# A change to a kernel

A Trainium2 kernel in Tile. Each change is traced through the code before it is run; then its result is given, and at the end why.

## The inputs

From the reference program:

~~~python
D_MODEL = 1024
BATCH = 1
SEQ = 256
DEPTH = 2
CHUNK = 64
D_MIX = D_MODEL
GM_WIDTH = D_MIX // 2
GM_HEADS = 8
GM_HEAD_DIM = GM_WIDTH // GM_HEADS
GM_BLOCK = 128
SB_WIDTH = D_MIX - GM_WIDTH
SB_HEADS = 8
SB_HEAD_DIM = SB_WIDTH // SB_HEADS
SB_BLOCK = 128
IN_COLS = 2 * GM_WIDTH + 3 * SB_WIDTH
PEER_HEADS = 8
PEER_QUERY_DIM = 256
PEER_HALF = PEER_QUERY_DIM // 2
N_KEYS = 128
N_EXPERTS = N_KEYS * N_KEYS
PEER_TOPK = 16
PEER_BLOCK = 128
ADA_SCALE = 0.5
EPS = 1e-6
RMS_EPS = 1e-6
SSD_WIDTH = D_MODEL
SSD_HEAD_DIM = 64
SSD_HEADS = SSD_WIDTH // SSD_HEAD_DIM
SSD_GROUPS = 2
SSD_HEADS_PER_GROUP = SSD_HEADS // SSD_GROUPS
SSD_STATE = 64
SSD_CONV = 4
SSD_CHUNK = 128
SSD_CONV_DIM = SSD_WIDTH + 2 * SSD_GROUPS * SSD_STATE
GLA_HEADS = 8
GLA_VALUE_WIDTH = D_MODEL
GLA_KEY_WIDTH = D_MODEL // 2
GLA_HEAD_K = GLA_KEY_WIDTH // GLA_HEADS
GLA_HEAD_V = GLA_VALUE_WIDTH // GLA_HEADS
GLA_GATE_RANK = 16
GLA_GATE_NORMALIZER = 16.0
GLA_CHUNK = 64
MOBA_HEADS = 16
def setup_inputs(seed=0):
    out = dict(first_inputs(seed))
    for name, value in second_inputs(seed + 1).items():
        if name != "x":
            out[name + "_2"] = value
    return out
def setup_inputs(seed=0):
    import zlib
    import numpy as np
    out = dict(_drawn_inputs(seed))
    spreads = {}
    factors = {'gm_vnorm': 3.579,
     'even_conv_b_2': 4.148,
     'even_ssd_norm_2': 4.938,
     'even_gate_b_2': 3.888,
     'even_gla_norm_2': 7.871,
     'odd_norm_2': 8.0,
     'final_norm_2': 2.736}
    for name, (base, spread) in spreads.items():
        noise = np.random.default_rng([zlib.crc32(name.encode()), seed]).standard_normal(out[name].shape)
        drawn = base * np.exp(spread * noise) if base else spread * noise
        out[name] = jnp.asarray(drawn.astype(out[name].dtype))
    for name, factor in factors.items():
        out[name] = (out[name] * factor).astype(out[name].dtype)
    return out
~~~

## The kernel

This version passes the check below. Parts that the changes do not touch are left out, as marked.

~~~python
from contextlib import ExitStack, nullcontext
import concourse.bass as bass
import concourse.tile as tile
from concourse import mybir
from concourse._compat import with_exitstack
from concourse.masks import make_identity
F32 = mybir.dt.float32
F32R = mybir.dt.float32r
BF16 = mybir.dt.bfloat16
F16 = mybir.dt.float16
I32 = mybir.dt.int32
U32 = mybir.dt.uint32
# ... lines 13 to 17 left out
S = 256
# ... lines 19 to 40 left out
def kernel_body(ctx: ExitStack, tc: tile.TileContext, x, cols, ada_w, w_in, gm_wt, gm_vnorm, w_out,
# ... lines 42 to 44 left out
    ve, se, pe, gp, sy = nc.vector, nc.scalar, nc.tensor, nc.gpsimd, nc.sync
    cst = ctx.enter_context(tc.tile_pool(name="cst", bufs=1))
    strm = ctx.enter_context(tc.tile_pool(name="strm", bufs=3))
# ... lines 48 to 72 left out
    sy.dma_start(col, cols)
    for t in range(T):
        sy.dma_start(X[:, t, :], x[t * 128:t * 128 + 128, :])
# ... lines 76 to 119 left out
        else:
            ve.tensor_tensor_reduce(junk, src, src, 1.0, 0.0, ALU.mult, ALU.add, dst)
    def split(raw, n, pool=None, tags=("hi", "lo"), bufs=None):
        pool = pool or strm
        kw = dict(bufs=bufs) if bufs else {}
        return split_to(pool.tile([128, n], F32R, name="hi", tag=tags[0], **kw),
                        pool.tile([128, n], F32R, name="lo", tag=tags[1], **kw), raw)
    def split_to(hi, lo, raw):
        se.activation(hi, raw, AF.Copy)
        tt(lo, raw, hi.bitcast(F32), ALU.subtract)
        return hi, lo
    def load(ap, shape=(128, 1024)):
        raw = strm.tile([128, 1024], F32, name="raw", tag="raw", bufs=3)
        v = raw
        if len(shape) == 3:
            v = raw.rearrange("p (a b) -> p a b", a=shape[1])
        sy.dma_start(v, ap)
        return raw
    def ht_tiles(pool=None, name="hT", nk=K8):
        pool = pool or htp
        return (pool.tile([128, nk, S], F32R, name=name + "_hi", tag=name + "_hi"),
                pool.tile([128, nk, S], F32R, name=name + "_lo", tag=name + "_lo"))
    def transposed(rows, gain, hl, k0=0, n=K8, name="tp"):
        hi, lo = hl
        for kk in range(n // 2):
            ps = bank(name)
            for j in range(2):
                k = 2 * kk + j
                for t in range(T):
                    pe.transpose(ps[:, j * S + t * 128:j * S + t * 128 + 128], rows[t][:, k * 128:k * 128 + 128], ident)
            if gain is None:
                d = slice(k0 + 2 * kk, k0 + 2 * kk + 2)
                se.activation(hi[:, d].rearrange("p a b -> p (a b)"), ps, AF.Copy)
                tt(lo[:, d].rearrange("p a b -> p (a b)"), ps, hi[:, d].rearrange("p a b -> p (a b)").bitcast(F32), ALU.subtract)
                continue
            for j in range(2):
                k = 2 * kk + j
                se.activation(hi[:, k0 + k, :], ps[:, j * S:j * S + S], AF.Copy, scale=gain[:, k:k + 1])
            for j in range(2):
                k = 2 * kk + j
                ve.scalar_tensor_tensor(lo[:, k0 + k, :], ps[:, j * S:j * S + S], gain[:, k:k + 1],
                                        hi[:, k0 + k, :].bitcast(F32), ALU.mult, ALU.subtract)
        return hl
    sums = cst.tile([128, T, 2, 8], F32, name="sums")
    parts = [[None, 0, None] for _ in range(T)]
    def x_sumsq(t, src, junk, q=0, mult=1.0 / D, eps=EPS):
        prev, n, cell = parts[t]
        if cell is not None:
            p = sml.tile([128, 1], F32, name="part", tag="ss")
            ts(p, cell[0], cell[1], prev, ALU.mult, ALU.add)
            prev = p
        dst = sums[:, t, q, n:n + 1]
        se.activation(junk, src, AF.Square, accum_out=dst)
        parts[t] = [eps if prev is None else prev, n + 1, (dst, mult)]
    def x_rstd(t, make=rsqrt):
        prev, _, (cell, mult) = parts[t]
        parts[t] = [None, 0, None]
        return make(cell, 1, mult, prev)
    def scaled(src, r):
        xn = strm.tile([128, D], F32, name="xn", tag="raw", bufs=3)
        for hf in range(2):
            c = slice(hf * 512, hf * 512 + 512)
            ts(xn[:, c], src[:, c], r, None, ALU.mult)
        return xn
    def turned(xn, at):
        for k in range(K8):
            pe.transpose(at(k), xn[:, k * 128:k * 128 + 128], ident)
    def mm_cols(dst, hT, w, c0, k, first, last):
        (hh, hl), (wh, wl) = hT, w
        pe.matmul(dst, lhsT=wh[:, c0:c0 + 128], rhs=hh[:, k, :], start=first, stop=False, skip_group_check=True)
        pe.matmul(dst, lhsT=wh[:, c0:c0 + 128], rhs=hl[:, k, :], start=False, stop=False, skip_group_check=True)
        pe.matmul(dst, lhsT=wl[:, c0:c0 + 128], rhs=hh[:, k, :], start=False, stop=last, skip_group_check=True)
    def mm_rows(dsts, hT, w, t, k, first, last, n=512):
        (hh, hl), (wh, wl) = hT, w
        a, b = hh[:, k, t * 128:t * 128 + 128], hl[:, k, t * 128:t * 128 + 128]
        mk = dict(skip_group_check=True)
        for g, d in enumerate(dsts):
            pe.matmul(d, lhsT=a, rhs=wh[:, g * n:g * n + n], start=first, stop=False, **mk)
            pe.matmul(d, lhsT=a, rhs=wl[:, g * n:g * n + n], start=False, stop=False, **mk)
        for g, d in enumerate(dsts):
# ... lines 200 to 211 stand in the diff
            else:
                raw = load(src)
            if k == 0:
                st[g] = acc(g)
                ts(st[g], raw, cact[:, 0:1], None, ALU.mult)
                return
            for c in [slice(0, 512), slice(512, 1024)] if halved else [slice(0, 1024)]:
                ve.scalar_tensor_tensor(st[g][:, c], raw[:, c], cact[:, k:k + 1], st[g][:, c], ALU.mult, ALU.add)
        def fin(g):
            ps = bank("ta" if g in late_groups else name)
            for j in range(8):
                pe.matmul(ps[:, j:j + 1], lhsT=st[g][:, j * 128:j * 128 + 128], rhs=ones, start=True, stop=True)
            store = lambda: tt(MOD[l][:, g * 8:g * 8 + 8], ps[:, 0:8], C("ada_b", l * 48 + g * 8, 8), ALU.add)
            if g in late_groups:
                return store
            store()
        for g in groups:
            for k in range(8):
                tasks.append(lambda g=g, k=k: part(g, k))
            (late if g in late_groups else tasks).append(lambda g=g: fin(g))
        return tasks
    def bcast_rows(dst, colv, scale=1.0):
        for hf in range(2):
            ps = bank("bc")
            for j in range(4):
                k = hf * 4 + j
                pe.matmul(ps[:, j * 128:j * 128 + 128], lhsT=colv[:, k:k + 1].to_broadcast([128, 128]), rhs=ident,
                          start=True, stop=True)
            ts(dst[:, hf * 512:hf * 512 + 512], ps, scale, None, ALU.mult)
    def gain1(l, g, norm, name):
        a = sml.tile([128, 8], F32, name=name, tag="gain1")
        ve.scalar_tensor_tensor(a, MOD[l][:, g * 8:g * 8 + 8], 1.0, C(norm, l * 8, 8), ALU.add, ALU.mult)
        return a
    def add_gated(acc, G, t, c, scr):
        n = c.stop - c.start
        tmp = scr.tile([128, 512], F32, name="gt", tag="gt", bufs=2)[:, :n]
        tt(tmp, acc, G[:, c], ALU.mult)
        tt(X[:, t, c], X[:, t, c], tmp, ALU.add)
        x_sumsq(t, X[:, t, c], tmp)
    bgq = []
    def fill(n=1):
        for _ in range(min(n, len(bgq))):
            with tc.issue_after(cur["free"].ins) if len(bgq) <= 2 and "free" in cur else nullcontext():
                bgq.pop(0)()
    def out_proj(acc, yT, w, k0, k1):
        for k in range(k0, k1):
            fill()
            hl = split(load(w[k * 128:k * 128 + 128, :]), 1024)
            for t in range(T):
                mm_rows([acc[t, 0], acc[t, 1]], yT, hl, t, k % 8, k == 0, False)
    def finish(held, epilogue, then, mid=()):
        E = mybir.EngineType
        with tc.manual_schedule(engines={E.PE, E.DVE, E.Activation}):
            n = len(held)
            half = [slice(0, 512), slice(512, 1024)]
            def products(t, hf, a, b):
                for i in range(a, b):
                    held[i](t, half[hf], i == n - 1)
            for hf in range(2):
                products(0, hf, 0, n)
                epilogue(0, half[hf])
            xn0 = then.rows(0)
            products(1, 0, 0, n)
            epilogue(1, half[0])
            products(1, 1, 0, max(0, n - 2))
            then.prepare(0)
            then.turn(xn0, 0)
            then.hi(0)
            products(1, 1, max(0, n - 2), n)
            epilogue(1, half[1])
            then.lo(0, 0)
            xn1 = then.rows(1)
            then.early(0)
            for f in [f() for f in mid]:
                f()
            then.prepare(1)
            then.lo(0, 1)
            then.turn(xn1, 1)
            then.hi(1)
            then.early(1)
# ... lines 292 to 294 left out
    class Norm:
# ... lines 296 to 307 left out
        def turn(self, xn, t):
            if t == 0:
                self.banks = [bank("tp") for _ in range(2 if self.apart else 4)]
            elif self.apart:
# ... lines 312 to 326 left out
        def lo(self, t, q):
# ... lines 328 to 334 left out
            for i in range(0, len(p), n):
                w = self.scr.tile([128, 512], F32, name="hfull", tag="hfull", bufs=1)
                for j, (k, src, c) in enumerate(p[i:i + n]):
# ... lines 338 to 367 left out
    class NextBlock(Norm):
        def __init__(self, scr, gain, lead):
            super().__init__(scr, gain, None, False, lead)
            self.w = scr.tile([128, D], F32, name="fn")
            sy.dma_start(self.w, row("final_norm").to_broadcast([128, D]))
# ... lines 373 to 418 left out
    def proj_cols(hT, src, lead=0):
# ... lines 420 to 423 left out
        for k in range(K8):
# ... lines 425 to 433 left out
            if k == lead - 1:
                for i, wh in enumerate(ws):
# ... lines 436 to 438 left out
    class Lead:
        def __init__(self, hT, ws, name, nb):
            self.hT, self.ws, self.name, self.nb, self.acc = hT, ws, name, nb, {}
        def parts(self, t):
            if t not in self.acc:
                self.acc[t] = [bank(self.name) for _ in range(self.nb)]
            return [(k, wh, wl, g, d) for k, wh, wl in self.ws for g, d in enumerate(self.acc[t])]
# ... lines 446 to 457 left out
    def lead_rows(src, n=3):
        ws = [(k,) + whole(src)(k) for k in range(n)]
        return lambda hT: Lead(hT, ws, "pw", 2)
    def lead_half(src, n=3):
# ... lines 462 to 481 left out
    def mixer(l, hT, then):
        with ExitStack() as es:
            scr = es.enter_context(tc.tile_pool(name=f"mx{l}", bufs=1))
            late = []
            if l == 0:
                ring = [scr.tile([128, 1024], F32, name=f"ada_raw{i}") for i in range(2)]
                ada_acc = lambda g: scr.tile([128, 1024], F32, name="ada_acc", tag="ada_acc", bufs=2)
                more = [scr.tile([128, n, 1024], F32, name="more", tag=tag) for n, tag in ((3, "aT"), (2, "Y"))]
                first_norm(scr, hT, ada_acc, ring + [m[:, i, :] for m in more for i in range(m.shape[1])])
                bgq.extend(ada_tasks(0, (2, 4, 3), ada_acc, ring, late=late, late_groups=(4, 3), halved=True))
# ... lines 492 to 511 left out
            sy.dma_start(wt, gm_wt[l])
            ve.memset(wt[64:128, :, 0:64], 0.0)
            sy.dma_start(vgn, gm_vnorm[l:l + 1, :].to_broadcast([128, 512]))
# ... lines 515 to 602 left out
            nxt = then(scr)
            ahead(whole(peer_wq[l, :, 0:1024]))
            finish(held, lambda t, c: add_gated(within(acc, t, c), G, t, c, scr), nxt, late)
    def first_norm(scr, hT, acc, ring):
# ... lines 607 to 609 left out
        tasks = ada_tasks(0, (1, 0), acc, ring, "ta")
        src = paired(w_in[0, :, 512:1024])
        with tc.manual_schedule(engines={E.PE, E.DVE, E.Activation}):
            tasks[0]()
            for t in range(T):
                x_sumsq(t, X[:, t, :], strm.tile([128, 1024], F32, name="junk", tag="raw", bufs=3))
            r = rsqrt(sums[:, :, 0, 0], T, 1.0 / D)
            for t in range(T):
                parts[t] = [None, 0, None]
                xn = strm.tile([128, D], F32, name="xn", tag="raw", bufs=3)
# ... lines 620 to 641 left out
    def peer(l, hT, then):
        with ExitStack() as es:
            scr = es.enter_context(tc.tile_pool(name=f"pr{l}", bufs=1))
            NY = 60
            Y = scr.tile([128, NY, S], F32, name="Wy", tag="Wy")
            W = scr.tile([128, 128 - NY, S], F32, name="Wx")
            row = lambda b: Y[:, b, :] if b < NY else W[:, b - NY, :]
            SC = [W[:, 52 + 8 * t:60 + 8 * t, :].rearrange("p a (b c) -> p (a b) c", c=128) for t in range(T)]
            qT = W[:, 36:52, :]
# ... lines 651 to 654 left out
            KT = W[:, 35, :].rearrange("p (a b) -> p a b", a=2)
            sy.dma_start(KT, peer_kt[l])
# ... lines 657 to 661 left out
            tk = Scr(W, 20)
            st = {}
# ... lines 664 to 682 left out
            def t_alloc(t):
                st[t] = dict(v=tk.tile([128, 16, 16], F32, name=f"v16{t}"), i=tk.tile([128, 16, 16], U32, name=f"i16{t}"),
# ... lines 685 to 689 left out
            def half(t, hh):
                if hh == 0:
                    t_alloc(t)
                s = st[t]
                top16([(s["v"][:, h, :], s["i"][:, h, :], SC[t][:, h, :]) for h in (hh, hh + 1)], 128, "s2a")
            def cands(t):
                s = st[t]
# ... lines 697 to 702 left out
            def final(t, h):
                s = st[t]
                top16([(s["tv"][:, i, :], s["tp"][:, i, :], s["cand"][:, i, :]) for i in (h, h + 1)], 64, "s2b")
            def pos(t):
                s = st[t]
# ... lines 708 to 713 left out
                for n, (p0, d) in enumerate(((16, 8), (40, 4), (56, 3))):
# ... lines 715 to 719 left out
            def lookup(t, g):
                s = st[t]
# ... lines 722 to 735 left out
            def shifted(t):
                s = st[t]
                e = s["e"] = tk.tile([128, 8, 16], F32, name=f"sm_e{t}")
                tt(e, s["tv"], s["tv"][:, :, 0:1].to_broadcast([128, 8, 16]), ALU.subtract)
            def soft(t):
                s = st[t]
# ... lines 742 to 747 left out
            def to_pairs(t):
                s = st[t]
                ps = two_banks("tr")[:, 0, :]
                for n, src in enumerate((s["ii"][:, 0], s["ii"][:, 1], s["e"])):
# ... lines 752 to 759 left out
            for t in range(T):
# ... lines 761 to 767 left out
                tasks.append((0.0, lambda t=t: after.append(lambda: se.activation(st[t]["e"], st[t]["e"], AF.Exp))))
# ... lines 769 to 776 left out
                L = scr.tile(shape, F16, name="L", tag="L", bufs=GL)
                it = iota2.rearrange("p (o i) q -> p o i q", o=1).to_broadcast(shape)
                tok = lambda a: a[:, p0:p0 + NG].rearrange("p (g o q) -> p g o q", o=1, q=2).to_broadcast(shape)
                tt(B, it, tok(i2T), ALU.is_equal)
                tt(L, it, tok(i1T), ALU.is_equal)
                tt(A, L, tok(gH), ALU.mult)
                tt(L, L, tok(gL), ALU.mult)
                return A, B, L
            def g_matmuls(p0, A, B, L):
                ps = two_banks("gg")
                for side in (A, L):
                    for n in range(NG):
                        a, q = divmod(n, 4)
                        pe.matmul(ps[:, a, q * 128:q * 128 + 128], lhsT=B[:, n // 2, :, n % 2], rhs=side[:, n // 2, :, n % 2],
                                  start=side is A and q == 0, stop=side is L, skip_group_check=True)
                return ps
            def g_store(p0, ps, nb):
                g3 = ps.rearrange("p g (q i) -> p (g q) i", q=4)
                for todo in (False, True):
                    for a, b0, b1 in ((Y, 0, NY), (W, NY, 128)):
                        wv, gv = a[:, :, p0:p0 + NG].rearrange("p i q -> p q i"), g3[:, :, b0:b1]
                        n = max(0, min(nb, b1) - b0)
                        if todo and n:
                            tt(wv[:, :, :n], gv[:, :, :n], wv[:, :, :n], ALU.mult)
                        if not todo and n < b1 - b0:
                            se.activation(wv[:, :, n:], gv[:, :, n:], AF.Copy)
            total = sum(w for w, _ in tasks) + 4 * 6.0
            spent = 0.0
            TK, GE = 54, 124
            ready, after, later = [], [], []
            st["groups"] = st["stored"] = 0
            def u_split(b):
                if b < 128:
                    ready.append(split(load(peer_ut[l, b]), 1024))
            def u_block(b):
                w = ready.pop(0)
                ps = bank("up")
                for k in range(K8):
                    mm_cols(ps[:, 0:256], hT, w, k * 128, k, k == 0, k == 7)
                P = st["stored"]
                if P:
                    se.activation(ps[:, :P], ps[:, :P], AF.Gelu_apprx_tanh)
                    later.append(lambda: tt(row(b)[:, :P], ps[:, :P], row(b)[:, :P], ALU.mult))
                if P < S:
                    se.activation(row(b)[:, P:], ps[:, P:256], AF.Gelu_apprx_tanh)
            def group(b):
                p0 = st["groups"]
                st["groups"] += NG
                abl = g_onehots(p0)
                def matmuls():
                    banks = g_matmuls(p0, *abl)
                    def store():
                        g_store(p0, banks, st["block"])
                        st["stored"] += NG
                    later.append(store)
                after.append(lambda: after.append(matmuls))
            small_banks(True)
            for t in range(T):
                for b in range(2):
                    scores(t, b)
            with tc.manual_schedule(engines={mybir.EngineType.PE, mybir.EngineType.DVE, mybir.EngineType.Activation}):
                for b in range(2):
                    u_split(b)
                for b in range(129):
                    st["block"] = b
                    u_split(b + 2)
                    now, later = later, []
                    for f in now:
                        f()
                    if b == 128:
                        break
                    now, after = after, []
                    while tasks and spent < (b + 1) * total / TK:
                        spent += tasks[0][0]
                        tasks.pop(0)[1]()
                    if b > TK and st["groups"] < S and st["groups"] < (b + 1 - TK) * S / (GE - TK):
                        group(b)
                    u_block(b)
                    for f in now:
                        f()
# ... lines 857 to 868 stand in the diff
                d = within(acc, t, s)
                mk = dict(skip_group_check=True)
                pe.matmul(d, lhsT=a, rhs=vh[:, s], start=first, stop=False, **mk)
                pe.matmul(d, lhsT=a, rhs=vl[:, s], start=False, stop=False, **mk)
                pe.matmul(d, lhsT=c, rhs=vh[:, s], start=False, stop=last, **mk)
            NH = 6
            sc2 = Scr(W, 32)
            G = sc2.tile([128, D], F32, name="G2")
            held, keep = [], None
            order = list(range(NY, NY + 32)) + list(range(NY)) + list(range(NY + 32, 128))
            hold = [100 + 4 * i for i in range(NH)]
            for i, b in enumerate(order):
                if v_fill and i >= 34:
                    for f in v_fill[(i - 34) * len(v_fill) // 88:(i - 33) * len(v_fill) // 88]:
                        f()
                raw = load(peer_v[l, b * 128:b * 128 + 128, :])
                if i not in hold:
                    vw = (split(raw, 1024), split(row(b), 256, scr, ("A", "B"), bufs=2))
                    for t in range(T):
                        for hf in range(2):
                            v_part(t, slice(hf * 512, hf * 512 + 512), vw, i == 0, False)
                else:
                    if keep is None:
                        keep = scr.tile([128, NH, 2560], F32R, name="keep", tag="Wy")
                    k = keep[:, len(held), :]
                    vw = (split_to(k[:, 0:1024], k[:, 1024:2048], raw), split_to(k[:, 2048:2304], k[:, 2304:2560], row(b)))
                    held.append(lambda t, c, last, vw=vw: v_part(t, c, vw, False, last))
                if i == 112:
                    bcast_rows(G, MOD[l][:, 40:48], 1.0 / GSCALE)
            nxt = then(sc2)
            finish(held, lambda t, c: nxt.add(within(acc, t, c), G, t, c, sc2), nxt)
    class Scr:
        def __init__(self, W, at):
            self.W, self.at, self.got = W, at, {}
        def tile(self, shape, dt, name=None, tag=None, bufs=1):
            n = 1
            for s in shape[1:]:
                n *= s
            words = n // 2 if dt == F16 else n
            r = -(-words // S)
            key = tag or name
            if key not in self.got:
                self.got[key] = [self.at, 0, bufs]
                self.at += r * bufs
            at, i, bufs = self.got[key]
            self.got[key][1] = (i + 1) % bufs
            v = self.W[:, at + i * r:at + i * r + r, :].rearrange("p a b -> p (a b)")[:, :words]
            if dt != F32:
                v = v.bitcast(dt)
            if len(shape) == 3:
                v = v.rearrange("p (a b) -> p a b", a=shape[1])
            elif len(shape) == 4:
                v = v.rearrange("p (a b c) -> p a b c", a=shape[1], b=shape[2])
            return v
    def row(name):
        o, w = ROWS[name]
        return rows[0:1, o:o + w]
    def bc(ap, shape):
        return ap.rearrange("p (a b) -> p a b", b=1).to_broadcast(shape)
    def final_norm(dst, gain, scr, name):
        g = scr.tile([128, D], F32, name=name)
        sy.dma_start(g, row(gain).to_broadcast([128, D]))
        for t in range(T):
            ve.scalar_tensor_tensor(dst[:, t, :], X[:, t, :], x_rstd(t), g, ALU.mult, ALU.mult)
    def softplus_parts(dst, v, scr, name):
        se.activation(dst, v, AF.Abs)
        se.activation(dst, dst, AF.Exp, scale=-1.0)
        se.activation(dst, dst, AF.Ln, bias=1.0)
    def add_plain(acc, t, c, scr, w=None, y=None):
        n = c.stop - c.start
        tt(X[:, t, c], acc, X[:, t, c], ALU.add)
        if w is None:
            x_sumsq(t, X[:, t, c], scr.tile([128, 512], F32, name="gt", tag="gt", bufs=2)[:, :n])
            return
        x_sumsq(t, X[:, t, c], scr.tile([128, 512], F32, name="gt", tag="gt", bufs=2)[:, :n])
        tt(y[:, c], X[:, t, c], w[:, c], ALU.mult)
    class Output(NoNorm):
        def __init__(self, scr):
            self.w, self.y = scr.tile([128, D], F32, name="fn_2"), scr.tile([128, T, D], F32, name="y")
            sy.dma_start(self.w, row("final_norm_2").to_broadcast([128, D]))
        def rows(self, t):
            if t == 0:
                return
            rs = [x_rstd(t, rsqrt_steps) for t in range(T)]
            for fs in zip(*(steps for _, steps in rs)):
                for f in fs:
                    f()
            for t in range(T):
                for hf in range(2):
                    c = slice(hf * 512, hf * 512 + 512)
                    y = self.y[:, t, c]
                    if hf:
                        se.activation(y, y, AF.Copy, scale=rs[t][0])
                    else:
                        ts(y, y, rs[t][0], None, ALU.mult)
                    sy.dma_start(out[0, t * 128:t * 128 + 128, c], y)
    def even(hT, then):
        with ExitStack() as es:
            scr = es.enter_context(tc.tile_pool(name="ev", bufs=1))
            sws = scr.tile([128, 256], F32, name="sws")
            sy.dma_start(sws.rearrange("p (k c) -> p k c", k=8), even_ws.rearrange("(k p) c -> p k c", p=128))
# ... lines 970 to 993 left out
            for i, n in enumerate(("dt_bias", "a_log", "d_skip")):
                sy.dma_start(hrow[:, i, :], row(n).to_broadcast([128, 16]))
            w2 = scr.tile([33, 512], F32, name="w2")
            gp.memset(w2, 0.0)
            sy.dma_start(w2[0:16, :], gate_w2)
            sy.dma_start(w2[32:33, :], row("gate_b"))
# ... lines 1000 to 1208 left out
            for n in range(3):
                s_n = scr.tile([128, 4, 256], F32, name=f"st{n}", tag=("M00", "M01", "M10")[n])
# ... lines 1211 to 1267 left out
            nxt = then(scr)
            finish(held, lambda t, c: add_plain(within(acc, t, c), t, c, scr), nxt)
# ... lines 1270 to 1429 left out
def layout(inputs):
# ... lines 1431 to 1443 left out
    return {
        "x": g["x"][0], "cols": cols, "ada_w": g["ada_w"], "w_in": g["w_in"],
# ... lines 1446 to 1457 left out
def kernel(**inputs):
# ... lines 1459 to 1469 left out
    for i, (shape, dtype) in enumerate(_OUTS):
# ... lines 1471 to 1476 left out
~~~

## The check

Each version is built for the chip and then run in the instruction-level simulator with its race detector on. The run must end, and the outputs must be finite and agree with the reference within bounds. A version can fail by a data race, a semaphore race, a deadlock, NaN or inf, wrong values, a read of memory that it has not written, or a refusal by the build. The simulator fills memory that was never written with NaN and refuses most reads of bytes that still belong to an earlier tile. Tile gives a tile its slot at its first write; tiles of one tag take their slots in the order in which the code first writes them, while other ready work may be reordered; a deadlock over slots is found when the kernel is built.

## Change 1, to the kernel above

~~~diff
--- before.py
+++ after.py
@@ -200,12 +200,27 @@
             pe.matmul(d, lhsT=b, rhs=wh[:, g * n:g * n + n], start=False, stop=last, **mk)
     cur = {}
     MOD = [cst.tile([128, 48], F32, name=f"mod{l}") for l in range(2)]
-    def ada_tasks(l, groups, acc, ring=None, name="ada", late=None, late_groups=(), halved=False):
+    def ada_source(l, g, k):
+        return ada_w[l, k * 128:k * 128 + 128, g * 1024:(g + 1) * 1024]
+    def ada_fetched(order, ring, depth):
+        st = {"issued": 0, "used": 0}
+        def nxt(l, g, k):
+            while st["issued"] < min(st["used"] + depth + 1, len(order)):
+                n = st["issued"]
+                sy.dma_start(ring[n % len(ring)], ada_source(*order[n]))
+                st["issued"] += 1
+            raw = ring[st["used"] % len(ring)]
+            st["used"] += 1
+            return raw
+        return nxt
+    def ada_tasks(l, groups, acc, ring=None, name="ada", late=None, late_groups=(), halved=False, fetched=None):
         tasks = []
         st = {"n": 0}
         def part(g, k):
-            src = ada_w[l, k * 128:k * 128 + 128, g * 1024:(g + 1) * 1024]
-            if ring:
+            src = ada_source(l, g, k)
+            if fetched:
+                raw = fetched(l, g, k)
+            elif ring:
                 raw = ring[st["n"] % len(ring)]
                 st["n"] += 1
                 sy.dma_start(raw, src)
@@ -857,12 +872,12 @@
             small_banks(False)
             fill(99)
             acc = out_banks()
-            v_fill = []
-            if l == 0:
-                flat = lambda a: a.rearrange("p a b -> p (a b)")
-                ring = [flat(W[:, 24 + 4 * i:28 + 4 * i, :]) for i in range(2)]
-                acc_of = lambda g: flat(W[:, 4 * g:4 * g + 4, :])
-                v_fill = ada_tasks(0, (5,), acc_of, ring) + ada_tasks(1, (1, 0, 2, 4, 3, 5), acc_of, ring)
+            flat = lambda a: a.rearrange("p a b -> p (a b)")
+            ring = [flat(W[:, 8 + 4 * i:12 + 4 * i, :]) for i in range(6)]
+            groups = [(0, 5)] + [(1, g) for g in (1, 0, 2, 4, 3)] if l == 0 else [(1, 5)]
+            fetched = ada_fetched([(a, g, k) for a, g in groups for k in range(8)], ring, 3)
+            acc_of = lambda n: lambda g: flat(W[:, 4 * (n % 2):4 * (n % 2) + 4, :])
+            v_fill = [f for n, (a, g) in enumerate(groups) for f in ada_tasks(a, (g,), acc_of(n), fetched=fetched)]
             def v_part(t, s, vw, first, last):
                 (vh, vl), (wh, wl) = vw
                 a, c = wh[:, t * 128:t * 128 + 128], wl[:, t * 128:t * 128 + 128]
~~~

### Trace

**Step 1. The hunks.**
- Hunk 1a: `ada_source` names the DRAM slice of `ada_w`, with the same indices as the removed `src` line.
- Hunk 1b: `ada_fetched(order, ring, depth)` issues loads ahead on the `sy` queue into `ring[n % len(ring)]` and returns the oldest unused slot.
- Hunk 1c: `ada_tasks` gains `fetched`, and `part` takes its `raw` from it.
- Hunk 2a: inside `peer`, the ring grows from two slots (W rows 24..31) to six (W rows 8..31). Accumulators move from rows `4*g` to two alternating places, rows 0..3 and 4..7.
- Hunk 2b: the group list changes. Layer 0 gets (0,5) and (1,1), (1,0), (1,2), (1,4), (1,3). Layer 1 now gets (1,5), where it had no tasks before. The buffer at stake is `MOD[1][:, 40:48]`.

**Step 2. Ring and accumulator rows.** The ring line is `W[:, 8 + 4 * i:12 + 4 * i, :]` for i in 0..5. Slot 0 is rows 8..11 and slot 5 is rows 28..31. The accumulators hold rows 0..7, so nothing overlaps. `sc2 = Scr(W, 32)` starts at row 32, so `G2` (1024 words, 4 rows) is rows 32..35.

Are rows 0..31 still holding expert weights when the fill starts? `order` begins with `range(NY, NY + 32)`, which is b = 60..91, or W rows 0..31, read at i = 0..31. The fill waits for `i >= 34`. All those reads precede the new writes in program order on the same tile W, and Tile adds the write-after-read waits. A `[128, 4, 256]` slice flattens to 1024 fp32, matching the DRAM slice `[128, 1024]`. The overlap suspicion goes away.

**Step 3. The prefetch counters.** With depth 3 and layer 0 the order has 48 entries.
- First call: used = 0, so issue while issued < min(4, 48). Slots 0..3 are loaded, slot 0 is returned, used = 1.
- Second call: issue up to 5, so load 4 goes to slot 4. Slot 1 is returned.
- Fourth call (used = 3): issue up to 7, so load 6 goes to slot 0, whose reader was the first call's part. That reader was already traced, so Tile orders load 6 after it.
- Last call (used = 47): the limit is 48, already reached. It returns slot 47 % 6 = 5, loaded by load 47.

Does the order of use equal `order`? Both come from `groups` outermost and k = 0..7 inside, and `tasks` appends the parts in that order with `fin` after them. They match, so each `raw` holds its own (l, g, k).

**Step 4. Alternating accumulators.** `acc_of(n)` closes over n by argument, so there is no late binding. Group n and group n+2 share rows. Group n's `fin` reads `st[g]` as `lhsT` before group n+2's k = 0 `ts` writes it, in program order inside W. The `st` dictionary is per `ada_tasks` call. The operands are fp32 in SBUF with the same engines as before.

**Step 5. When layer 0's tasks run.** There are 6 × 9 = 54 tasks. At iteration i the tasks run up to `(i - 33) * 54 // 88`. The `fin` of (0,5) is task index 8, so it needs a bound of 9: at i - 33 = 15, 15 × 54 = 810, and 810 // 88 = 9. That is i = 48, before `if i == 112: bcast_rows(G, MOD[l][:, 40:48], ...)`. Layer 0's gate is ready. All 54 are done at i = 121, before layer 1 starts.

**Step 6. When layer 1's tasks run.** For l = 1, `groups` is `[(1, 5)]`, giving 8 parts and one `fin`: 9 tasks. The same slicing spreads nine tasks over 88 iterations:
- i = 42: 9 × 9 = 81, 81 // 88 = 0, nothing.
- i = 43: 90 // 88 = 1, so task 0 (k = 0) runs.
- i = 111: 78 × 9 = 702, 702 // 88 = 7, so tasks 0..6 have run.
- i = 112: 79 × 9 = 711, 711 // 88 = 8, so task 7 (k = 7) runs.
- i = 120: 87 × 9 = 783, 783 // 88 = 8, nothing.
- i = 121: 88 × 9 = 792, 792 // 88 = 9, so task 8, `fin`, runs.

`fin` holds the only printed writer of these columns: `store = lambda: tt(MOD[l][:, g * 8:g * 8 + 8], ...)` with g = 5, which is columns 40..47. It runs at i = 121.

**Step 7. Who reads these columns first?** At i = 112, `bcast_rows(G, MOD[l][:, 40:48], 1.0 / GSCALE)` with l = 1 uses `colv[:, k:k + 1].to_broadcast([128, 128])` as a matmul operand for all eight columns. This read is traced nine iterations before `fin`. Does another line fill them? The old layer 0 list contained `ada_tasks(1, (1, 0, 2, 4, 3, 5), ...)`, which wrote group 5 during layer 0. The new layer 0 list ends at (1,3). The mixer's printed call handles layer 0 groups 2, 4, 3, and `first_norm` handles 1, 0. No printed line writes columns 40..47 of `MOD[1]` earlier.

Could Tile move the read behind the store? It tracks dependences from the order of the code, so the later store becomes a write after that read and is held behind it. The ordering preserves the fault on every schedule.

**Step 8. What the read finds.** `MOD` comes from `cst`, a pool with `bufs=1` entered at the start, with a distinct name per layer. Columns 0..39 of `MOD[1]` were written during layer 0, so the tile has its slot, but columns 40..47 were never written. The simulator fills them with NaN. If the read were let through, `G` would be NaN, and `nxt.add(... G ...)` would carry it into X and the outputs.

**Step 9. Remaining places.** `bank("ada")` is now also requested in layer 1. The bank helper is left out, though the same call is made in layer 0. No other new operand is illegal.

**Step 10. Weighing.** The single finding is certain on any schedule: layer 1's gate columns are read at i = 112 and first written at i = 121. The first event is the read of never-written SBUF. NaN downstream would be its consequence if the read were let through, and is the nearest alternative name for the same failure.

Verdict before the run: it reads memory that it has not written, or goes out of bounds (chance of passing: 3 in 100).

### Result

The version read memory that it had not written, or went out of bounds.

~~~text
RuntimeError: Attempt to read data for sbuf tensor mod1_102 (id: 18) accessed memory that's uninitialized
~~~

## Trying a fix

Step 7 of the trace found this fault, and step 8 its unwritten columns: tensor mod1_102 in the message is MOD[1], read at i = 112, while fin comes at i = 121. The repair moves bcast_rows to i = 122, which leaves the change's fill pacing and prefetch alone.

~~~diff
--- before.py
+++ after.py
@@ -909,5 +909,5 @@
                     vw = (split_to(k[:, 0:1024], k[:, 1024:2048], raw), split_to(k[:, 2048:2304], k[:, 2304:2560], row(b)))
                     held.append(lambda t, c, last, vw=vw: v_part(t, c, vw, False, last))
-                if i == 112:
+                if i == 122:
                     bcast_rows(G, MOD[l][:, 40:48], 1.0 / GSCALE)
             nxt = then(sc2)
~~~

The last slice of v_fill runs at the top of i = 121 in both layers, so MOD[l][:, 40:48] is stored before the broadcast at i = 122, and G is still built before finish. G takes W rows 32..35, last read as weights at i = 95. The new risks are small: bcast_rows asks for its banks later, through a left-out helper, and a fault in layer 1's first use of the ring may have been hidden. Chance of passing: 90 in 100.

The patched version passed the check.

The pass confirms that the broadcast came before the store. Moving it cures the fault: layer 1 now reads group 5 after `fin`, at i = 122. No order is added beyond that, and the change's prefetch and layer 1's group 5 both stay. The broadcast now stands ten iterations later, in layer 0 too. The line before `nxt = then(sc2)` would also do. The patched version was not run on a chip.

## Why change 1 failed

Tile's waits follow program order, so with the reader traced first, no wait can supply the value. The old code was protected because layer 0's list held `ada_tasks(1, (1, 0, 2, 4, 3, 5), ...)`. A chip would be harmed too (not run): by the code, the gate would be built from whatever those bytes held.

The trace in hindsight. The forecast was right. Steps 6 and 7 decided it, and recounted they hold, as do step 5's counts for layer 0. The failing run settles that `mod1` was read unwritten; it names neither the columns nor the matmul, but the patched version, in which only the broadcast's iteration differs, passes and so bears out that reader. Step 9 rested on the left-out `bank` helper; the patched version keeps that layer 1 call and passed. Step 7's search for another writer covers only printed lines, and both runs support it.

To carry over. When a change moves a producer into a list spread over loop iterations, compute, for every list length, the iteration in which the task that stores the value runs, and compare it with the iteration that reads the value. Tasks of other groups may run after the read, as they do in layer 0.
